# Sliding-window attention layer: second query group's head sums of squares moved to GpSimd, with the ScalarE softmax order and the TensorE x transposes rearranged around it

A Trainium2 kernel in raw Bass, reviewed for correctness before it was run.

## The reference

~~~python
import jax, jax.numpy as jnp
from jax import lax
import numpy as np
D_MODEL = 1024
BATCH = 1
SEQ = 256
DEPTH = 2
RMS_EPS = 1e-6
L2_EPS = 1e-6
NEG_INF = -1e30
DN_HEADS = 4
DN_HEAD_DIM = 128
DN_WIDTH = DN_HEADS * DN_HEAD_DIM
DN_CONV = 4
DN_CHUNK = 64
SC_GROUPS = 4
SC_WIDTH = SC_GROUPS * 128
SC_CONV = 3
SWA_Q_HEADS = 16
SWA_KV_HEADS = 2
SWA_HEAD_DIM = 64
SWA_WINDOW = 128
SWA_BLOCK = 128
FFN_DIM = 3584
N_EXPERTS = 8
TOP_K = 2
EXPERT_DIM = 3584
EVEN_IN_SIZES = (DN_WIDTH, DN_WIDTH, DN_WIDTH,
                 DN_WIDTH,
                 DN_HEADS, DN_HEADS,
                 SC_WIDTH, SC_WIDTH, SC_WIDTH)
EVEN_IN = sum(EVEN_IN_SIZES)
EVEN_MIX = DN_WIDTH + SC_WIDTH
ODD_IN_SIZES = (SWA_Q_HEADS * SWA_HEAD_DIM, SWA_KV_HEADS * SWA_HEAD_DIM, SWA_KV_HEADS * SWA_HEAD_DIM)
ODD_IN = sum(ODD_IN_SIZES)
ODD_MIX = SWA_Q_HEADS * SWA_HEAD_DIM
kernel_name = "hybrid_deltanet_shortconv_swa_moe"
def rms_norm(x, w):
    xf = x.astype(jnp.float32)
    y = xf * lax.rsqrt(jnp.mean(xf * xf, axis=-1, keepdims=True) + RMS_EPS)
    return (y * w.astype(jnp.float32)).astype(x.dtype)
def l2_norm(x):
    xf = x.astype(jnp.float32)
    return xf * lax.rsqrt(jnp.sum(xf * xf, axis=-1, keepdims=True) + L2_EPS)
def split_cols(t, sizes):
    offs = np.cumsum(sizes)[:-1].tolist()
    return jnp.split(t, offs, axis=-1)
def causal_depthwise_conv(x, w):
    width, ch = w.shape
    return lax.conv_general_dilated(
        x, w[:, None, :].astype(x.dtype), window_strides=(1,),
        padding=[(width - 1, 0)], dimension_numbers=('NWC', 'WIO', 'NWC'),
        feature_group_count=ch)
def gated_delta_rule(q, k, v, g, beta):
    bsz, seqlen, nh, dk = q.shape
    dv = v.shape[-1]
    c = DN_CHUNK
    nc = seqlen // c
    def chunks(t):
        t = t.astype(jnp.float32).reshape((bsz, nc, c, nh) + t.shape[3:])
        return jnp.moveaxis(t, 3, 1)
    q, k, v, g, beta = (chunks(t) for t in (q, k, v, g, beta))
    q = q * (dk ** -0.5)
    g_cum = jnp.cumsum(g, axis=-1)
    causal = jnp.tril(jnp.ones((c, c), dtype=bool))
    strict = jnp.tril(jnp.ones((c, c), dtype=bool), k=-1)
    diff = g_cum[..., :, None] - g_cum[..., None, :]
    decay = jnp.where(causal, jnp.exp(jnp.where(causal, diff, 0.0)), 0.0)
    k_beta = k * beta[..., None]
    v_beta = v * beta[..., None]
    lower = jnp.where(strict, jnp.einsum('bhnid,bhnjd->bhnij', k_beta, k) * decay, 0.0)
    eye = jnp.broadcast_to(jnp.eye(c, dtype=jnp.float32), lower.shape)
    t_inv = lax.linalg.triangular_solve(lower, eye, left_side=True, lower=True,
                                        unit_diagonal=True)
    u = jnp.einsum('bhnij,bhnjd->bhnid', t_inv, v_beta)
    w = jnp.einsum('bhnij,bhnjd->bhnid', t_inv, k_beta * jnp.exp(g_cum)[..., None])
    q_dec = q * jnp.exp(g_cum)[..., None]
    attn = jnp.einsum('bhnid,bhnjd->bhnij', q, k) * decay
    k_dec = k * jnp.exp(g_cum[..., -1:] - g_cum)[..., None]
    g_end = jnp.exp(g_cum[..., -1])
    def step(state, xs):
        q_n, w_n, u_n, a_n, kd_n, ge_n = xs
        v_new = u_n - jnp.einsum('bhcd,bhde->bhce', w_n, state)
        o_n = (jnp.einsum('bhcd,bhde->bhce', q_n, state)
               + jnp.einsum('bhij,bhje->bhie', a_n, v_new))
        state = state * ge_n[..., None, None] + jnp.einsum('bhcd,bhce->bhde', kd_n, v_new)
        return state, o_n
    xs = tuple(jnp.moveaxis(t, 2, 0) for t in (q_dec, w, u, attn, k_dec, g_end))
    s0 = jnp.zeros((bsz, nh, dk, dv), jnp.float32)
    _, o = lax.scan(step, s0, xs)
    return jnp.transpose(o, (1, 0, 3, 2, 4)).reshape(bsz, seqlen, nh, dv)
def even_mixer(h, w_in, conv_qkv, a_log, dt_bias, o_norm, conv_sc, w_out):
    bsz, seqlen, _ = h.shape
    proj = jnp.einsum('bsd,de->bse', h, w_in)
    q, k, v, z, a, b, bg, cg, xin = split_cols(proj, EVEN_IN_SIZES)
    qkv = jax.nn.silu(causal_depthwise_conv(jnp.concatenate([q, k, v], axis=-1), conv_qkv))
    q, k, v = jnp.split(qkv, 3, axis=-1)
    hs = (bsz, seqlen, DN_HEADS, DN_HEAD_DIM)
    q = l2_norm(q.reshape(hs))
    k = l2_norm(k.reshape(hs))
    v = v.reshape(hs)
    beta = jax.nn.sigmoid(b.astype(jnp.float32))
    g = -jnp.exp(a_log.astype(jnp.float32)) * jax.nn.softplus(
        a.astype(jnp.float32) + dt_bias.astype(jnp.float32))
    o = gated_delta_rule(q, k, v, g, beta)
    o = rms_norm(o, o_norm) * jax.nn.silu(z.astype(jnp.float32).reshape(hs))
    o = o.reshape(bsz, seqlen, DN_WIDTH).astype(h.dtype)
    y_sc = bg * causal_depthwise_conv(cg * xin, conv_sc)
    mix = jnp.concatenate([o, y_sc], axis=-1)
    return jnp.einsum('bse,ed->bsd', mix, w_out)
def sliding_window_attention(q, k, v, sinks):
    bsz, seqlen, nq, hd = q.shape
    nkv = k.shape[2]
    grp = nq // nkv
    blk = SWA_BLOCK
    nb = seqlen // blk
    qb = q.reshape(bsz, nb, blk, nkv, grp, hd)
    pad = ((0, 0), (blk, 0), (0, 0), (0, 0))
    kp = jnp.pad(k, pad).reshape(bsz, nb + 1, blk, nkv, hd)
    vp = jnp.pad(v, pad).reshape(bsz, nb + 1, blk, nkv, hd)
    kw = jnp.concatenate([kp[:, :-1], kp[:, 1:]], axis=2)
    vw = jnp.concatenate([vp[:, :-1], vp[:, 1:]], axis=2)
    sink = sinks.astype(jnp.float32).reshape(nkv, grp)[None, :, :, None, None]
    qpos = jnp.arange(blk)[:, None] + blk
    kpos = jnp.arange(2 * blk)[None, :]
    rel = qpos - kpos
    band = (rel >= 0) & (rel < SWA_WINDOW)
    scale = hd ** -0.5
    def block(args):
        n, qn, kn, vn = args
        s = jnp.einsum('bqhgd,bkhd->bhgqk', qn, kn).astype(jnp.float32) * scale
        valid = band & (kpos + (n - 1) * blk >= 0)
        s = jnp.where(valid, s, NEG_INF)
        m = jnp.maximum(jnp.max(s, axis=-1, keepdims=True), sink)
        p = jnp.exp(s - m)
        denom = jnp.sum(p, axis=-1, keepdims=True) + jnp.exp(sink - m)
        pr = (p / denom).astype(vn.dtype)
        return jnp.einsum('bhgqk,bkhd->bqhgd', pr, vn)
    o = lax.map(block, (jnp.arange(nb), jnp.moveaxis(qb, 1, 0),
                        jnp.moveaxis(kw, 1, 0), jnp.moveaxis(vw, 1, 0)))
    return jnp.moveaxis(o, 0, 1).reshape(bsz, seqlen, nq, hd)
def odd_mixer(h, w_in, q_norm, k_norm, sinks, w_out):
    bsz, seqlen, _ = h.shape
    proj = jnp.einsum('bsd,de->bse', h, w_in)
    q, k, v = split_cols(proj, ODD_IN_SIZES)
    q = rms_norm(q.reshape(bsz, seqlen, SWA_Q_HEADS, SWA_HEAD_DIM), q_norm)
    k = rms_norm(k.reshape(bsz, seqlen, SWA_KV_HEADS, SWA_HEAD_DIM), k_norm)
    v = v.reshape(bsz, seqlen, SWA_KV_HEADS, SWA_HEAD_DIM)
    o = sliding_window_attention(q, k, v, sinks).reshape(bsz, seqlen, ODD_MIX)
    return jnp.einsum('bse,ed->bsd', o, w_out)
def swiglu(h, w1, w3, w2):
    a = jax.nn.silu(jnp.einsum('bsd,df->bsf', h, w1)) * jnp.einsum('bsd,df->bsf', h, w3)
    return jnp.einsum('bsf,fd->bsd', a, w2)
def moe_swiglu(h, w_router, w1, w3, w2):
    logits = jnp.einsum('bsd,de->bse', h, w_router).astype(jnp.float32)
    top_val, top_idx = lax.top_k(logits, TOP_K)
    top_gate = jax.nn.softmax(top_val, axis=-1)
    gates = jnp.sum(jax.nn.one_hot(top_idx, N_EXPERTS, dtype=jnp.float32)
                    * top_gate[..., None], axis=-2).astype(h.dtype)
    y = jnp.zeros_like(h)
    for e in range(N_EXPERTS):
        y = y + gates[..., e:e + 1] * swiglu(h, w1[e], w3[e], w2[e])
    return y
def setup_inputs(seed: int = 0) -> dict:
    key = jax.random.key(seed)
    ks = iter(jax.random.split(key, 32))
    f32 = jnp.float32
    ne = (DEPTH + 1) // 2
    no = DEPTH // 2
    def dense(shape, fan_in):
        return jax.random.normal(next(ks), shape, f32) * (fan_in ** -0.5)
    def gain(shape):
        return 1.0 + 0.05 * jax.random.normal(next(ks), shape, f32)
    x = jax.random.normal(next(ks), (BATCH, SEQ, D_MODEL), f32)
    a_init = jax.random.uniform(next(ks), (ne, DN_HEADS), f32, 1.0, 16.0)
    dt = jnp.exp(jax.random.uniform(next(ks), (ne, DN_HEADS), f32,
                                    float(np.log(1e-3)), float(np.log(1e-1))))
    return {
        "x": x,
        "ev_norm1": gain((ne, D_MODEL)),
        "ev_w_in": dense((ne, D_MODEL, EVEN_IN), D_MODEL),
        "ev_conv_qkv": dense((ne, DN_CONV, 3 * DN_WIDTH), DN_CONV),
        "ev_a_log": jnp.log(a_init),
        "ev_dt_bias": dt + jnp.log(-jnp.expm1(-dt)),
        "ev_o_norm": gain((ne, DN_HEAD_DIM)),
        "ev_conv_sc": dense((ne, SC_CONV, SC_WIDTH), SC_CONV),
        "ev_w_out": dense((ne, EVEN_MIX, D_MODEL), EVEN_MIX),
        "ev_norm2": gain((ne, D_MODEL)),
        "ev_ffn_w1": dense((ne, D_MODEL, FFN_DIM), D_MODEL),
        "ev_ffn_w3": dense((ne, D_MODEL, FFN_DIM), D_MODEL),
        "ev_ffn_w2": dense((ne, FFN_DIM, D_MODEL), FFN_DIM),
        "od_norm1": gain((no, D_MODEL)),
        "od_w_in": dense((no, D_MODEL, ODD_IN), D_MODEL),
        "od_q_norm": gain((no, SWA_HEAD_DIM)),
        "od_k_norm": gain((no, SWA_HEAD_DIM)),
        "od_sinks": 0.5 * jax.random.normal(next(ks), (no, SWA_Q_HEADS), f32),
        "od_w_out": dense((no, ODD_MIX, D_MODEL), ODD_MIX),
        "od_norm2": gain((no, D_MODEL)),
        "od_router": dense((no, D_MODEL, N_EXPERTS), D_MODEL),
        "od_moe_w1": dense((no, N_EXPERTS, D_MODEL, EXPERT_DIM), D_MODEL),
        "od_moe_w3": dense((no, N_EXPERTS, D_MODEL, EXPERT_DIM), D_MODEL),
        "od_moe_w2": dense((no, N_EXPERTS, EXPERT_DIM, D_MODEL), EXPERT_DIM),
    }
def reference(x, ev_norm1, ev_w_in, ev_conv_qkv, ev_a_log, ev_dt_bias, ev_o_norm,
              ev_conv_sc, ev_w_out, ev_norm2, ev_ffn_w1, ev_ffn_w3, ev_ffn_w2,
              od_norm1, od_w_in, od_q_norm, od_k_norm, od_sinks, od_w_out, od_norm2,
              od_router, od_moe_w1, od_moe_w3, od_moe_w2):
    for layer in range(DEPTH):
        i = layer // 2
        if layer % 2 == 0:
            x = x + even_mixer(rms_norm(x, ev_norm1[i]), ev_w_in[i], ev_conv_qkv[i],
                               ev_a_log[i], ev_dt_bias[i], ev_o_norm[i], ev_conv_sc[i],
                               ev_w_out[i])
            x = x + swiglu(rms_norm(x, ev_norm2[i]), ev_ffn_w1[i], ev_ffn_w3[i], ev_ffn_w2[i])
        else:
            x = x + odd_mixer(rms_norm(x, od_norm1[i]), od_w_in[i], od_q_norm[i],
                              od_k_norm[i], od_sinks[i], od_w_out[i])
            x = x + moe_swiglu(rms_norm(x, od_norm2[i]), od_router[i], od_moe_w1[i],
                               od_moe_w3[i], od_moe_w2[i])
    return x
_drawn_inputs = setup_inputs
def setup_inputs(seed=0):
    import zlib
    import numpy as np
    out = dict(_drawn_inputs(seed))
    spreads = {}
    factors = {'od_q_norm': 2.837, 'od_k_norm': 2.747, 'od_sinks': 16.594}
    for name, (base, spread) in spreads.items():
        noise = np.random.default_rng([zlib.crc32(name.encode()), seed]).standard_normal(out[name].shape)
        drawn = base * np.exp(spread * noise) if base else spread * noise
        out[name] = __import__('jax').numpy.asarray(drawn.astype(out[name].dtype))
    for name, factor in factors.items():
        out[name] = (out[name] * factor).astype(out[name].dtype)
    return out
~~~

## The kernel before

This version passed the check below.

Parts that the change does not touch are left out, as marked.

~~~python
from contextlib import ExitStack
import numpy as np
import concourse.bass as bass
from concourse import mybir
F32 = mybir.dt.float32
F32R = mybir.dt.float32r
I32 = mybir.dt.int32
U32 = mybir.dt.uint32
ALU = mybir.AluOpType
ACT = mybir.ActivationFunctionType
AX = mybir.AxisListType
P = 128
D = 1024
T = 256
TT = T // P
KD = D // P
H = 4
GW = 512
F = 3584
NF = F // GW
FC = GW // P
NE = 8
CAP = 3 * P // 4
PASSES = -(-T // CAP)
QH, KVH, HD = 16, 2, 64
GRP = QH // KVH
UNIT = KD * GW
HALF = UNIT // 2
NS = 3
EPS = 1e-6
NEG = -1e30
LEVELS = 6
# ... lines 33 to 36 left out
U_ROUTER = U_OUT1 + 2
U_MOE = U_ROUTER + 1
U_PASS = 3 * NF * NE
EVEN_COL = {U_Q: 0, U_K: 512, U_V: 1024, U_Z: 1536, U_BG: 2056, U_CG: 2568, U_XIN: 3080}
C_ID, C_UI, C_US, C_ONE, C_IOTA, C_TOK, C_MAIN = 0, 128, 256, 384, 512, 640, 642
C_LEV = C_MAIN
C_MASK = C_LEV + (LEVELS + 1) * B64
C_ALL = C_MASK + 2 * P
ARENA = 10304
# ... lines 46 to 64 left out
def build_program(nc, a, out):
    with ExitStack() as ctx:
        def sb(name, shape, dt=F32):
            return ctx.enter_context(nc.sbuf_tensor(name, shape, dt))
        def sem(names):
            return [ctx.enter_context(nc.semaphore(n)) for n in names.split()]
# ... lines 71 to 81 left out
        xn_rows = nc.dram_tensor("xn_rows", (T, D), F32, kind="Internal").ap()
# ... lines 83 to 106 left out
        Q, K, V = ar(0, H, T), ar(1024, H, T), ar(2048, H, T)
        conv_in = [ar(3072 + H * (3 + T) * n, H, 3 + T) for n in range(3)]
        sq = [ar(6180, H, T), ar(3072, H, T)]
        KN = ar(3072, 2, H, P)
# ... lines 111 to 122 left out
        HALVES = (slice(0, B64), slice(B64, P))
# ... lines 124 to 160 left out
        ps = [ctx.enter_context(nc.psum_tensor(f"ps{n}", [P, GW], F32)) for n in range(8)]
# ... lines 162 to 177 left out
        QUARTERS = [slice(n * UNIT // 4, (n + 1) * UNIT // 4) for n in range(4)]
# ... lines 179 to 182 left out
        TURN = {0: ps[0:4], 1: ps[4:8], 2: ps[0:4], 3: ps[4:8]}
        ADDED = {1: (out_added, 0), 2: (y_added, 0), 3: (out_added, 4)}
# ... lines 185 to 198 left out
        def split_hi(act, u, s, n, size=UNIT, halves=(0, 1)):
# ... lines 200 to 202 left out
            for h in halves:
                part = slice(h * size // 2, (h + 1) * size // 2)
                act.copy(whi[s][:, part], raw[s][:, part]).then_inc(hi_ready, 1)
        def split_lo(dve, u, s, size=UNIT, halves=(0, 1)):
            for h in halves:
# ... lines 208 to 213 left out
        def lo_u(dve, u, size=UNIT):
            split_lo(dve, u, u % NS, size)
        def product(pe, to, lhi, llo, rhi, rlo, first, last):
            pe.matmul(to, lhi, rhi, start=first, stop=False)
            pe.matmul(to, lhi, rlo, start=False, stop=False)
            return pe.matmul(to, llo, rhi, start=False, stop=last)
        def tokens_by_columns(pe, u, to, tile, n=GW, s=None, left=None, fresh=None):
            s = u % NS if s is None else s
            lh, ll = left or (hThi[:, :, tile * P:tile * P + P], hTlo[:, :, tile * P:tile * P + P])
# ... lines 223 to 252 left out
        def dve_root(dve, n, link):
            dve.wait_ge(n_sq, TT + 4 * n)
            link(dve.tensor_tensor(ss, parts[:, 0], parts[:, 1], ALU.add))
            dve.tensor_scalar(ss, ss, 1.0 / D, EPS, ALU.mult, ALU.add).then_inc(n_ms, 1)
            dve.wait_ge(n_rt, n + TT)
            link(dve.reciprocal(rs, rs))
            dve.nop().then_inc(rs_ready, 1)
        def pe_turn_x(pe, n, h):
            for t in range(TT):
                pe.wait_ge(*added(n, h, t))
# ... lines 263 to 272 left out
        def dve_first_norm(dve, link):
            for t in range(TT):
                col = slice(t, t + 1)
                dve.wait_ge(n_sq, t + 1)
                dve.tensor_scalar(ss[:, col], ss[:, col], 1.0 / D, EPS, ALU.mult, ALU.add).then_inc(n_ms, 1)
                dve.wait_ge(n_rt, t + 1)
                link(dve.reciprocal(rs[:, col], rs[:, col]))
# ... lines 280 to 348 left out
        def dve_aT(dve, g, at=0):
            dve.wait_ge(aThi_ready, g)
            dve.tensor_tensor(aTlo[:, at, :, 0:CAP], by_slot(TP[0]), aThi[:, at, :, 0:CAP].bitcast(F32),
                              ALU.subtract).then_inc(aTlo_ready, 1)
        def pe_up(pe, u, s, to):
            tokens_by_columns(pe, u, to[:, :], 0, s=s, left=(hThi[:, :, 0:P], hTlo[:, :, 0:P])).then_inc(unit_used, 1)
        def pe_turn(pe, g):
            pe.wait_ge(a_ready, g + 1)
            for c in range(FC):
                ins = pe.transpose(by_slot(TP[0])[:, c, :], actf[0:CAP, 0, c * P:c * P + P], ident[0:CAP, 0:CAP])
            ins.then_inc(aT_ps, 1)
        def down(pe, to, s, half, first, last, at=0):
            wh, wl = band(whi[s], FC, D), band(wlo[s], FC, D)
            n = slice(half * GW, half * GW + GW)
            for c in range(FC):
                ins = product(pe, to, aThi[:, at, c], aTlo[:, at, c], wh[:, c, n], wl[:, c, n],
                              first and c == 0, last and c == FC - 1)
            return ins
        (pads, wab_hi, wab_lo, ab_done, proj_taken, gates_in, gates_exp, g_ready, gc_ps,
         conv_done, silu_done, l2_sq, l2_ps, l2_ms, l2_rt, row_ready, row_ps, eG_ready,
         diff_ready, dec_exp, nat_ps, nat_ready, kk_ps, kk_taken, qdec_ready, tri_init, aoff_ready,
         m1_ps, m1_ready, upd_ps, T_ready, B_ready, u_ps, u_ready, s1_ps, s1_ready, ws_ps, vnew_ready,
         o_ps, o_sq, o_ssq, o_ms, o_rt, mix_ready, mix_hi, mix_lo, x_ps, x_ready, b_ps, B_last, z_half, delta_done) = sem(
            "pads wab_hi wab_lo ab_done proj_taken gates_in gates_exp g_ready gc_ps "
            "conv_done silu_done l2_sq l2_ps l2_ms l2_rt row_ready row_ps eG_ready "
# ... lines 374 to 376 left out
        PROJ = [ps[4:6], ps[6:8], ps[0:2]]
        O = [ps[4], ps[6]]
        OUT0 = [(ps[3], ps[0]), (ps[1], ps[2])]
        SUMS, ROWS = ps[7], (ps[5], ps[4])
        ab_chan = ar(9400 + KD * 2 * H, T)[0:2 * H]
        ab_rows, = sem("ab_rows")
        BANKS = [0, 1, 0, 1, 0, 1, 2]
        PAIR = [slice(0, 2), slice(2, 4)]
        NAT = [4, 5, 2, 3]
        BLOCKS = [(t, b) for t in range(TT) for b in range(2)]
        def pair_of(bank):
            return bank[:, 0:2 * B64].rearrange("p (h i) -> p h i", i=B64)
        def four(bank):
            return bank[:, 0:H * B64].rearrange("p (h i) -> p h i", i=B64)
        brow_taken, tap_ready = sem("brow_taken tap_ready")
        def even_sync(sp):
            for t in range(TT):
# ... lines 394 to 403 left out
        def even_scalar(act):
# ... lines 405 to 412 left out
            act_turned(act, 0, 1)
            for n, part in enumerate(QUARTERS):
                act.wait_ge((first_rows, raw_full[U_Q])[n // 2], 16)
                act.copy(whi[U_Q][:, part], raw[U_Q][:, part]).then_inc(*((q_hi, 1) if n < 3 else (hi_ready, 2)))
            for u in (U_K, U_V):
                hi_u(act, u)
# ... lines 419 to 505 left out
        def even_vector(dve):
# ... lines 507 to 517 left out
            dve_turned(dve, 0, 1)
            for n, part in enumerate(QUARTERS):
                dve.wait_ge(*((q_hi, n + 1) if n < 3 else (hi_ready, 2)))
                dve.tensor_tensor(wlo[U_Q][:, part], raw[U_Q][:, part], whi[U_Q][:, part].bitcast(F32),
                                  ALU.subtract).then_inc(*((q_lo, 1) if n < 3 else (lo_ready, 2)))
            dve.wait_ge(ab_done, 1)
# ... lines 524 to 584 left out
            dve.wait_ge(l2_ps, 1)
            dve.tensor_scalar(rr, ps[0][:, 64:64 + 4 * H].rearrange("p (a t h) -> p a t h", a=2, t=TT), EPS, None,
                              ALU.add).then_inc(l2_ms, 1)
            dve.wait_ge(lo_ready, 2 * U_Z + 2)
# ... lines 589 to 676 left out
            for t in range(TT):
                dve.wait_ge(o_ssq, t + 1)
                link(dve.tensor_tensor(om[:, t, :], SUMS[:, t * H:t * H + H], so2[:, t, :], ALU.mult))
                dve.tensor_scalar(om[:, t, :], om[:, t, :], EPS, None, ALU.add).then_inc(o_ms, 1)
                x = Q[:, :, t * P:t * P + P]
                link(dve.scalar_tensor_tensor(x, heads(O[t]), onorm, zs[:, :, t * P:t * P + P], ALU.mult, ALU.mult))
# ... lines 683 to 707 left out
        def even_tensor(pe):
# ... lines 709 to 722 left out
            def project(n, cs=range(H)):
# ... lines 724 to 727 left out
                for c in cs:
                    ch = slice(c * P, c * P + P)
                    to = pairs(PROJ[BANKS[n]][c // 2])[:, c % 2, :]
                    for k in range(KD):
                        if u != U_Q and c == 0 and k % 4 == 0:
                            pe.wait_ge(lo_ready, 2 * u + k // 4 + 1)
                        if (u, c) == (U_Q, 0) and k % 2 == 0:
                            pe.wait_ge(*((q_lo, k // 2 + 1) if k < 6 else (lo_ready, 2)))
                        ins = product(pe, to, wh[:, k, ch], wl[:, k, ch], hThi[:, k, :], hTlo[:, k, :],
                                      k == 0, k == KD - 1)
                    if (n, c) == (6, 1):
# ... lines 739 to 892 left out
            for h in range(2):
                for t in range(TT):
                    ins = project_out(h, t, range(H))
                    ins.then_inc(*((delta_done, 1) if (h, t) == (1, 1) else ((out_ps, unit_used)[t], 1)))
            pe_turn_x(pe, 1, 0)
            project_out(1, 1, range(H, KD)).then_inc(unit_used, 1)
        u0, n0 = U_FFN, U_FFN // NS
# ... lines 900 to 903 left out
        FIRST_TURN = ps[6:8]
        YQ = [(t, h) for h in range(2) for t in range(TT)]
# ... lines 906 to 980 left out
        def dense_tensor(pe):
            def up(u, s, to, free=None):
                for t in range(TT):
                    if free is not None:
                        pe.wait_ge(aTlo_ready, free + t + 1)
                    ins = tokens_by_columns(pe, u, to[t][:, :], t, s=s)
                ins.then_inc(unit_used, 1)
            def up_first(t, ks):
# ... lines 989 to 1012 left out
            up_first(0, low)
            pe_turn_x(pe, 1, 1)
            up_first(1, low)
            up_first(0, high)
            up_first(1, high).then_inc(unit_used, 1)
            up(u0 + 1, 1, H3)
            def step(i, first=False):
                w1, w3, w2 = unit_of(i)
                pe.wait_ge(sil_ready, 2 * i)
                up(w1, 2, H1, None if first else 2 * i - 2)
                pe.wait_ge(a_ready, 2 * i)
                if first:
                    turn(0, FIRST_TURN)
                up(w3, 0, H3)
                pe.wait_ge(lo_ready, 2 * w2 + 2)
                for h in range(2):
                    down_part(i - 1, 1, 0, h, first, False)
                turn(i)
                for h in range(2):
                    ins = down_part(i - 1, 1, 1, h, first, False)
                ins.then_inc(unit_used, 1)
            step(1, True)
            with pe.Fori(2, NF) as i:
                step(i)
            pe.wait_ge(lo_ready, 2 * down_unit(NF - 1) + 2)
            for n, (t, h) in enumerate(YQ):
                ins = down_part(NF - 1, 2, t, h, False, True)
                ins.then_inc(y_done if n < 3 else unit_used, 1)
                if n == 2:
                    pe_turn_x(pe, 2, 0)
        (qkv_ps, qkv_taken, h_sq, h_ms, h_rt, k_ready, qT_ps, qT_ready, kT_ready, sc_ps, neg_max,
         p_ready, pT_ps, pT_ready, pT_late, av_ps, es_in, es_exp, recip_ready, recip_ps, recip_taken, ao_ready, aoT_hi, aoT_lo, mask_ready) = sem(
            "qkv_ps qkv_taken h_sq h_ms h_rt k_ready qT_ps qT_ready kT_ready sc_ps neg_max "
            "p_ready pT_ps pT_ready pT_late av_ps es_in es_exp recip_ready recip_ps recip_taken ao_ready aoT_hi aoT_lo mask_ready")
        QK = QH + KVH
        def place(h):
            return 2 * (h % 2) + h // 2
        GROUPS = [(QH * HD, 2 * KVH * HD, slice(QH, QK)), (0, GW, slice(0, QH // 2)), (GW, GW, slice(QH // 2, QH))]
        QBANK = [7, 6, 0, 1]
        BLOCK = [(0, 0), (1, 0), (0, 1), (1, 1)]
        def group(j):
            t, b = BLOCK[j // 2]
            return t, 2 * b + j % 2
        mask_r, ident_r = aThi[:, 0, 0:2], aThi[:, 1, 0]
        neg_sinks = smax[0]
        OT, RECIP = ps[6], ps[7]
        recip_cols = ar(4608, 4, P)
        OUT = [ps[0:2], ps[2:4]]
        def ao(m):
            t, b = BLOCK[m]
            return qkv[:, t, b * GW:b * GW + GW].rearrange("p (c i) -> p c i", c=4)
        def ao_place(m):
            t, b = BLOCK[m]
            return slice(4 * b, 4 * b + 4), slice(t * P, t * P + P)
        KV_PS = [ps[4], ps[6]]
        def squared(c, t, hs):
            return hsq[:, t, hs] if c < 2 else ar(8448 + 1024 * t, QH // 2, HD)
        def heads_of(t, hs):
            return qkv[:, t, hs.start * HD:hs.stop * HD].rearrange("p (h d) -> p h d", d=HD)
        def odd_sync(sp):
            for u in (U_OUT1, U_OUT1 + 1, U_ROUTER):
                load(sp, u, u % NS, *odd_unit(u))
            first_loads(sp, U_MOE, moe_col(w1m, 0), moe_col(w3m, 0))
        def odd_scalar(act):
            act.dma_start(masks, a["consts"][:, C_MASK:C_ALL].rearrange("p (a i) -> p a i", a=2)).then_inc(mask_in, 16)
            act_turned(act, 2, 1)
            act_square(act, 2, 1, 1)
            act_root(act, 2)
            hi_u(act, U_IN1 + 2)
            act.wait_ge(rs_ready, 2)
            def take_turned(b):
                act.wait_ge(qT_ps, b + 2)
                act.activation(qT[:, 2 * b:2 * b + 2, :], pairs(ps[QBANK[b]]), ACT.Copy, scale=qgain).then_inc(qT_ready, 1)
            act.wait_ge(mask_in, 16)
            act.copy(mask_r, masks).then_inc(mask_ready, 1)
            act.copy(ident_r, ident).then_inc(mask_ready, 1)
            def head_root(c):
                hs = GROUPS[c][2]
                act.wait_ge(h_ms, c + 1)
                act.activation(hrs[:, :, hs], hss[:, :, hs], ACT.Sqrt, scale=float(HD) if c else 1.0).then_inc(h_rt, 1)
            late = U_OUT1 + 1
            def exps(j, four=range(4)):
                t, g = group(j)
                keys = P * (1 + t)
                if j >= 2:
                    act.wait_ge(pT_ps, j - 1)
                act.wait_ge(neg_max, j + 1)
                for h in four:
                    hh = 4 * g + h
                    at, to = (h // 2) * keys, place(h) * keys
                    act.activation(prob[j % 2][:, to:to + keys], ps[2 * (j % 2) + h % 2][:, at:at + keys], ACT.Exp,
                                   scale=hrs[:, t, hh:hh + 1], bias=nmax[t][:, hh:hh + 1], accum_out=rsum[t][:, hh:hh + 1]).then_inc(p_ready, 1)
                if j % 2 and 3 in four:
                    hs = slice(4 * g - 4, 4 * g + 4)
                    act.wait_ge(es_in, j // 2 + 1)
                    act.activation(esink[t][:, hs], esink[t][:, hs], ACT.Exp).then_inc(es_exp, 1)
            for c, (col, n, hs) in enumerate(GROUPS):
                for t in range(TT):
                    if t == 0:
# ... lines 1112 to 1116 left out
                    if (c, t) == (1, 0):
                        hi_u(act, U_OUT1)
                    if (c, t) == (2, 0):
                        exps(0)
                        exps(1)
                act.wait_ge(qkv_taken, 2 * c + 2)
                for t in range(TT):
                    act.activation(squared(c, t, hs), heads_of(t, hs), ACT.Square).then_inc(h_sq, 1)
                if c == 1:
                    split_hi(act, late, late % NS, late // NS, halves=(0,))
                if c < 2:
                    head_root(c)
                if c == 1:
                    take_turned(0)
                    take_turned(1)
                    split_hi(act, late, late % NS, late // NS, halves=(1,))
            def turned_late(j):
                act.wait_ge(pT_ps, j + 1)
                act.wait_ge(av_ps, j - 1)
                act.copy(probT[j % 2][:, 4:8, :], ps[5][:, :].rearrange("p (c i) -> p c i", c=4)).then_inc(pT_late, 1)
            def take_recips(m):
                act.wait_ge(recip_ps, m + 1)
                act.wait_ge(ao_ready, m)
                act.copy(recip_cols, heads(RECIP)).then_inc(recip_taken, 1)
            def out_hi(m):
                ks, tok = ao_place(m)
                act.wait_ge(ao_ready, m + 1)
                act.copy(hThi[:, ks, tok], ao(m)).then_inc(aoT_hi, 1)
            exps(2)
            take_recips(0)
            exps(3, (0, 1))
            act.wait_ge(h_ms, 3)
            turned_late(2)
            exps(3, (2, 3))
            head_root(2)
            act.activation(rcol, rcol, ACT.Exp)
            turned_late(3)
            exps(4)
            out_hi(0)
            take_recips(1)
            exps(5)
            out_hi(1)
            hi_u(act, U_ROUTER, KD * NE)
            exps(6)
            take_recips(2)
            exps(7, (0, 1))
            turned_late(6)
            exps(7, (2, 3))
            out_hi(2)
            turned_late(7)
            take_recips(3)
            out_hi(3)
            act.dma_start(route_gain, a["od_norm2"].to_broadcast([P, D])).then_inc(gain_in, 16)
            hi_u(act, U_MOE)
            for t in range(TT):
                act_square(act, 3, 0, t)
            act_square(act, 3, 1, 0)
            act.wait_ge(unit_used, U_ROUTER)
            act_turned(act, 3, 0)
        def odd_vector(dve):
            link = linker(dve)
            dve_turned(dve, 2, 1)
            dve_root(dve, 2, link)
            lo_u(dve, U_IN1 + 2)
# ... lines 1181 to 1184 left out
            def maxima(j):
                t, g = group(j)
                keys = P * (1 + t)
                dve.wait_ge(sc_ps, j + 1)
                hs = slice(4 * g, 4 * g + 4)
                for b in range(2):
                    x = ps[2 * (j % 2) + b][:, 0:2 * keys].rearrange("p (h k) -> p h k", h=2)
                    dve.tensor_reduce(smax[1][:, hs].rearrange("p (m b) -> p b m", b=2)[:, b], x, AX.X,
                                      ALU.max).then_inc(dve_step, 1)
                steps["dve"] += 2
                dve.wait_ge(dve_step, steps["dve"])
                link(dve.scalar_tensor_tensor(nmax[t][:, hs], smax[1][:, hs], -1.0, hrs[:, t, hs], ALU.mult, ALU.mult))
                dve.tensor_tensor(nmax[t][:, hs], nmax[t][:, hs], neg_sinks[:, hs], ALU.min).then_inc(neg_max, 1)
            def turned(j):
                dve.wait_ge(pT_ps, j + 1)
# ... lines 1200 to 1203 left out
            def recips(m):
                t, b = BLOCK[m]
                hs = slice(8 * b, 8 * b + 8)
                dve.wait_ge(p_ready, 8 * (m + 1))
                dve.wait_ge(es_exp, m + 1)
                link(dve.tensor_tensor(rsum[t][:, hs], rsum[t][:, hs], esink[t][:, hs], ALU.add))
                link(dve.reciprocal(rsum[t][:, hs], rsum[t][:, hs]))
                if m == 2:
                    dve.wait_ge(qT_ps, 5)
                dve.tensor_copy(ao(m).rearrange("p c (h d) -> p (c h) d", h=2),
                                along(rsum[t][:, hs], HD)).then_inc(recip_ready, 1)
            def outputs(m):
                dve.wait_ge(recip_taken, m + 1)
# ... lines 1217 to 1223 left out
            def sink_terms(m):
                t, b = BLOCK[m]
                hs = slice(8 * b, 8 * b + 8)
                dve.wait_ge(neg_max, 2 * m + 2)
                dve.tensor_tensor(esink[t][:, hs], sinks[:, hs], nmax[t][:, hs], ALU.add).then_inc(es_in, 1)
            def head_squares(c):
                hs = GROUPS[c][2]
                for t in range(TT):
                    dve.wait_ge(h_sq, TT * c + t + 1)
                    dve.tensor_reduce(hss[:, t, hs], squared(c, t, hs), AX.X, ALU.add).then_inc(dve_step, 1)
                steps["dve"] += TT
                dve.wait_ge(dve_step, steps["dve"])
                dve.tensor_scalar(hss[:, :, hs], hss[:, :, hs], 1.0 / HD, EPS, ALU.mult, ALU.add).then_inc(h_ms, 1)
            def head_factors(c):
                hs = GROUPS[c][2]
                dve.wait_ge(h_rt, c + 1)
                link(dve.reciprocal(hrs[:, :, hs], hrs[:, :, hs]))
            head_squares(0)
            head_factors(0)
            for t in range(TT):
                x = heads_of(t, GROUPS[0][2])
                link(dve.tensor_tensor(x, x, along(hrs[:, t, QH:QK], HD), ALU.mult))
                for m in range(2):
                    dve.tensor_tensor(kdup[:, t, :, m, :], x, over_heads(knw, KVH), ALU.mult).then_inc(k_ready, 1)
            lo_u(dve, U_OUT1)
            dve.wait_ge(qT_ps, 1)
            dve.tensor_copy(kT, pairs(ps[6])).then_inc(kT_ready, 1)
            head_squares(1)
            head_factors(1)
            late = U_OUT1 + 1
            split_lo(dve, late, late % NS, halves=(0,))
            maxima(0)
            maxima(1)
            sink_terms(0)
            split_lo(dve, late, late % NS, halves=(1,))
            for j in range(8):
                if j % 2:
                    recips(j // 2)
                turned(j)
                if j == 2:
                    take_turned(2)
                    take_turned(3)
                    head_factors(2)
                if j + 2 < 8:
                    maxima(j + 2)
                if j % 2 and j > 1:
                    out_lo(j // 2 - 1)
                if j == 6:
                    lo_u(dve, U_ROUTER, KD * NE)
                if j == 1:
                    head_squares(2)
                if j % 2:
                    if j < 7:
                        sink_terms(j // 2 + 1)
                    outputs(j // 2)
            out_lo(3)
            for n in range(4):
                if n == 3:
                    lo_u(dve, U_MOE)
                t, h = divmod(n, 2)
                dve.wait_ge((out_ps, unit_used)[t], (3 + h, U_OUT1 + h + 1)[t])
                x = xres[:, t, h * GW:h * GW + GW]
                dve.tensor_tensor(x, x, OUT[t][h][:, :], ALU.add).then_inc(out_added, 1)
            dve_turned(dve, 3, 0)
        def odd_tensor(pe):
            pe_turn_x(pe, 2, 1)
            def turn_q(b):
                for k in (2 * b, 2 * b + 1):
                    for t in range(TT):
                        ins = pe.transpose(pairs(ps[QBANK[b]])[:, k % 2, t * P:t * P + P],
                                           qkv[:, t, k * P:k * P + P], ident)
                ins.then_inc(qT_ps, 1)
            def keys_values():
                s, n = U_IN1 % NS, GROUPS[0][1]
                wh, wl = band(whi[s], KD, n), band(wlo[s], KD, n)
                for b in range(4):
                    pe.wait_ge(lo_ready, 2 * U_IN1 + b // 2 + 1)
                    pe.wait_ge(hT_ready, 8 + b + 1)
                    for t in range(TT):
                        tok = slice(t * P, t * P + P)
                        for k in (2 * b, 2 * b + 1):
                            ins = product(pe, KV_PS[t][:, 0:n], hThi[:, k, tok], hTlo[:, k, tok], wh[:, k], wl[:, k],
                                          k == 0, k == KD - 1)
                        if b == 3:
                            ins.then_inc((qkv_ps, unit_used)[t], 1)
            def scores(j):
                t, g = group(j)
                keys = P * (1 + t)
                m = mask_r[:, 1 - t:2].rearrange("p a i -> p (a i)")
                for b in range(2):
                    pe.matmul(ps[2 * (j % 2) + b][:, 0:2 * keys].rearrange("p (h k) -> p h k", h=2), ident_r,
                              over_heads(m, 2), start=True, stop=False)
                for h in range(4):
                    hh = 4 * g + h
                    rows = slice(HD * (hh % 2), HD * (hh % 2) + HD)
                    at = (h // 2) * keys
                    ins = pe.matmul(ps[2 * (j % 2) + h % 2][:, at:at + keys], qT[rows, hh // 2, t * P:t * P + P],
                                    kT[rows, hh // GRP, 0:keys], start=False, stop=h >= 2)
                ins.then_inc(sc_ps, 1)
            def queries(t, ks):
                s, tok = (U_IN1 + 2) % NS, slice(t * P, t * P + P)
                wh, wl = band(whi[s], KD, GW), band(wlo[s], KD, GW)
                for k in ks:
                    ins = product(pe, ps[4 + t][:, :], hThi[:, k, tok], hTlo[:, k, tok], wh[:, k], wl[:, k],
                                  k == 0, k == KD - 1)
                return ins
            for c, (col, n, hs) in enumerate(GROUPS):
                if c == 0:
                    keys_values()
                if c == 2:
                    pe.wait_ge(lo_ready, 2 * (U_IN1 + 2) + 2)
                    queries(0, range(KD // 2))
                    pe.wait_ge(kT_ready, 1)
                    pe.wait_ge(qkv_taken, 4)
                    turn_q(0)
                    turn_q(1)
# ... lines 1340 to 1364 left out
            def values(j):
                t, g = group(j)
                b, part = g // 2, 2 * (g % 2)
                pe.wait_ge(pT_ready, j + 1)
                if t:
# ... lines 1370 to 1373 left out
                for kb in range(1 + t):
                    v = qkv[:, kb, (QK + b) * HD:(QK + b + 1) * HD]
                    for odd in range(2):
                        ins = pe.matmul(heads(OT)[HD * odd:HD * odd + HD, part:part + 2, :], v,
                                        pT[:, 2 * odd:2 * odd + 2, kb], start=kb == 0, stop=kb == t)
                ins.then_inc(av_ps, 1)
# ... lines 1380 to 1416 left out
            project_out(1, 1, range(KD // 2))
            pe_turn_x(pe, 3, 0)
            project_out(1, 1, range(KD // 2, KD)).then_inc(unit_used, 1)
        (rt_in, rt_exp, rank_in, rank_ps, flag_ready, sel_ready, ix_ps, ix_ready, xn_out, xg_in, xg_ps, gate_ready, xghi_ready,
         xglo_ready, ys_ready, sc_sent, rcol_ready) = sem(
            "rt_in rt_exp rank_in rank_ps flag_ready sel_ready ix_ps ix_ready xn_out xg_in xg_ps gate_ready xghi_ready "
            "xglo_ready ys_ready sc_sent rcol_ready")
        FIRST, GATHER = [ps[4], ps[7]], [H1[1], H3[1]]
        G0 = 2 * NF + 1
        second = sm(468, TT)
        by_expert = Psel[0:NE].rearrange("p t i -> p (t i)")
        rt_rows, rt_ps, first_sil, sil_ps = sem("rt_rows rt_ps first_sil sil_ps")
        old_in, y_half = sem("old_in y_half")
        sil_slots = actf[0:CAP, 1, :]
        def slots_of(t):
# ... lines 1432 to 1444 left out
        def experts_sync(sp):
# ... lines 1446 to 1474 left out
            sp.nop()
        def experts_gpsimd(pool):
            pool.wait_ge(out_added, 8)
            pool.dma_start(out_t, xres[:, :, :]).then_inc(sc_sent, 16)
            pool.wait_ge(xn_ready, 2 * TT)
            pool.dma_start(xn_rows.rearrange("(t p) d -> p t d", p=P), xn).then_inc(xn_out, 16)
            def gather(n):
                pool.wait_ge(ix_ready, n + 1)
                pool.wait_ge(xg_ps, n)
                if n == 1:
                    pool.wait_ge(xn_out, 16)
                pool.indirect_dma_start(xg[0:CAP], None, xn_rows, bass.IndirectOffsetOnAxis(
                    ap=slot_tok[0:CAP, n:n + 1], axis=0)).then_inc(xg_in, 16)
            def scatter_add(n):
                pool.wait_ge(ys_ready, 2 * n + 2)
                pool.wait_ge(sc_sent, 16 * n + 16)
                taken = min(CAP, T - CAP * (n // NE))
                pool.indirect_dma_start(out[0], bass.IndirectOffsetOnAxis(ap=slot_tok[0:taken, n:n + 1], axis=0),
                                        ys[0:taken], None, compute_op=ALU.add).then_inc(sc_sent, 16)
            def gather_sums(n):
                pool.wait_ge(xg_ps, n + 1)
                pool.wait_ge(sc_sent, 16 * n + 16)
                pool.indirect_dma_start(xg[0:CAP], None, out[0], bass.IndirectOffsetOnAxis(
                    ap=slot_tok[0:CAP, n:n + 1], axis=0)).then_inc(old_in, 16)
            def scatter(n):
                pool.wait_ge(ys_ready, 2 * n + 2)
                taken = min(CAP, T - CAP * (n // NE))
                pool.indirect_dma_start(out[0], bass.IndirectOffsetOnAxis(ap=slot_tok[0:taken, n:n + 1], axis=0),
                                        ys[0:taken], None).then_inc(sc_sent, 16)
            def moe(n0):
# ... lines 1505 to 1511 left out
            moe(0)
            pool.wait_ge(flag_ready, 1)
            more = pool.value_load(flag[0:1, 0:1], min_val=0, max_val=1)
            with pool.If(more == 1):
                for q in range(1, PASSES):
                    moe(NE * q)
                pool.wait_ge(sc_sent, 16 * PASSES * NE + 16)
            pool.wait_ge(sc_sent, 16 * NE + 16)
        def experts_scalar(act):
            act_turned(act, 3, 1)
# ... lines 1522 to 1730 left out
        def experts_tensor(pe):
            pe_turn_x(pe, 3, 1)
            def dense(t, ks):
                wh, wl = band(whi[0], KD, GW), band(wlo[0], KD, GW)
# ... lines 1735 to 1840 left out
                    gather_silu()
                    pe.wait_ge(xglo_ready, 2)
                    pe_up(pe, u + 1, 1, H3[0])
                else:
                    index(q, 0)
                    turn_in(n0)
                    pe.wait_ge(xglo_ready, 2 * n0 + 2)
                    pe_up(pe, u, 0, H1[0])
                    pe_up(pe, u + 1, 1, H3[0])
                expert(q, 0)
                with pe.Fori(1, NE - 1) as e:
                    expert(q, e)
                expert(q, NE - 1)
                down_product(tiles(q, NE, -1), expert_down_unit(q, NE - 1), 2, False, True, at=1, half=y_half)
            moe(0)
            pe.wait_ge(flag_ready, 1)
            more = pe.value_load(flag[0:1, 0:1], min_val=0, max_val=1)
            with pe.If(more == 1):
                for q in range(1, PASSES):
                    moe(q)
            pe.nop()
        with nc.Block() as block:
            @block.sync
            def _(sp):
                even_sync(sp)
                dense_sync(sp)
                odd_sync(sp)
                experts_sync(sp)
            @block.gpsimd
            def _(pool):
                experts_gpsimd(pool)
            @block.scalar
            def _(act):
                even_scalar(act)
                dense_scalar(act)
                odd_scalar(act)
                experts_scalar(act)
            @block.vector
            def _(dve):
                even_vector(dve)
                dense_vector(dve)
                odd_vector(dve)
                experts_vector(dve)
            @block.tensor
            def _(pe):
                even_tensor(pe)
                dense_tensor(pe)
                odd_tensor(pe)
                experts_tensor(pe)
_INS = ["x", "ev_w_in", "ev_w_out", "ev_ffn_w1", "ev_ffn_w3", "ev_ffn_w2", "od_w_in", "od_w_out", "od_norm2", "od_router", "od_moe_w1", "od_moe_w3", "od_moe_w2"]
def layout(inputs):
    arrays = {n: np.ascontiguousarray(inputs[n]) for n in _INS}
    row = lambda v: np.broadcast_to(np.asarray(v).reshape(1, -1), (P, np.asarray(v).size))
    arrays["params"] = np.ascontiguousarray(np.concatenate([
        row(inputs["ev_a_log"]), row(inputs["ev_dt_bias"]), np.asarray(inputs["ev_o_norm"]).reshape(P, 1),
        np.tile(np.asarray(inputs["od_q_norm"]).reshape(-1, 1), (2, 1)), np.zeros((P, 2), np.float32),
        np.asarray(inputs["ev_conv_qkv"])[0].reshape(4, 3 * H, P).transpose(2, 1, 0).reshape(P, 12 * H),
        np.asarray(inputs["ev_conv_sc"])[0].reshape(3, H, P).transpose(2, 1, 0).reshape(P, 3 * H),
        row(inputs["od_k_norm"]), row(inputs["od_sinks"])], axis=1))
    gains = np.stack([np.asarray(inputs[n]).reshape(KD, P).T for n in ("ev_norm1", "ev_norm2", "od_norm1", "od_norm2")], axis=1)
    wab = np.asarray(inputs["ev_w_in"])[0][:, 4 * GW:4 * GW + 2 * H].reshape(KD, P, 2 * H).transpose(1, 0, 2)
# ... lines 1902 to 1904 left out
def kernel(**inputs):
# ... lines 1906 to 1909 left out
    aps = {n: nc.dram_tensor(f"in_{n}", v.shape, F32, kind="ExternalInput").ap() for n, v in arrays.items()}
    out = nc.dram_tensor("out", (1, T, D), F32, kind="ExternalOutput").ap()
# ... lines 1912 to 1915 left out
~~~

## The change

The sums of squares for query heads 8 to 15 leave the busy Vector engine. GpSimd folds the squared tile in place by halving, six adds from width 64 to 1, then applies the mean and epsilon and raises `h_ms` for the ScalarE root. ScalarE can then take the late half of the transposed probabilities one head earlier. The second half of the x transposes is issued after the first block of the key/value projection, so TensorE starts that projection sooner.

~~~diff
--- before.py
+++ after.py
@@ -1043,8 +1043,9 @@
         (qkv_ps, qkv_taken, h_sq, h_ms, h_rt, k_ready, qT_ps, qT_ready, kT_ready, sc_ps, neg_max,
          p_ready, pT_ps, pT_ready, pT_late, av_ps, es_in, es_exp, recip_ready, recip_ps, recip_taken, ao_ready, aoT_hi, aoT_lo, mask_ready) = sem(
             "qkv_ps qkv_taken h_sq h_ms h_rt k_ready qT_ps qT_ready kT_ready sc_ps neg_max "
             "p_ready pT_ps pT_ready pT_late av_ps es_in es_exp recip_ready recip_ps recip_taken ao_ready aoT_hi aoT_lo mask_ready")
+        h_sum, = sem("h_sum")
         QK = QH + KVH
         def place(h):
             return 2 * (h % 2) + h // 2
         GROUPS = [(QH * HD, 2 * KVH * HD, slice(QH, QK)), (0, GW, slice(0, QH // 2)), (GW, GW, slice(QH // 2, QH))]
@@ -1072,8 +1073,20 @@
         def odd_sync(sp):
             for u in (U_OUT1, U_OUT1 + 1, U_ROUTER):
                 load(sp, u, u % NS, *odd_unit(u))
             first_loads(sp, U_MOE, moe_col(w1m, 0), moe_col(w3m, 0))
+        def odd_gpsimd(pool):
+            hs = GROUPS[2][2]
+            part = ar(ARENA - 2048, TT, 1024)[:, :, 192:192 + GW].rearrange("p t (h d) -> p t h d", d=HD)
+            pool.wait_ge(h_sq, TT * 3)
+            for n in range(6):
+                w = HD >> (n + 1)
+                if n:
+                    pool.wait_ge(h_sum, n)
+                to = part[:, :, :, 0:w] if n < 5 else hss[:, :, hs].unsqueeze(3)
+                pool.tensor_tensor(to, part[:, :, :, 0:w], part[:, :, :, w:2 * w], ALU.add).then_inc(h_sum, 1)
+            pool.wait_ge(h_sum, 6)
+            pool.tensor_scalar(hss[:, :, hs], hss[:, :, hs], 1.0 / HD, EPS, ALU.mult, ALU.add).then_inc(h_ms, 1)
         def odd_scalar(act):
             act.dma_start(masks, a["consts"][:, C_MASK:C_ALL].rearrange("p (a i) -> p a i", a=2)).then_inc(mask_in, 16)
             act_turned(act, 2, 1)
             act_square(act, 2, 1, 1)
@@ -1143,12 +1156,11 @@
                 act.wait_ge(ao_ready, m + 1)
                 act.copy(hThi[:, ks, tok], ao(m)).then_inc(aoT_hi, 1)
             exps(2)
             take_recips(0)
-            exps(3, (0, 1))
-            act.wait_ge(h_ms, 3)
+            exps(3, (0,))
             turned_late(2)
-            exps(3, (2, 3))
+            exps(3, (1, 2, 3))
             head_root(2)
             act.activation(rcol, rcol, ACT.Exp)
             turned_late(3)
             exps(4)
@@ -1269,10 +1281,8 @@
                 if j % 2 and j > 1:
                     out_lo(j // 2 - 1)
                 if j == 6:
                     lo_u(dve, U_ROUTER, KD * NE)
-                if j == 1:
-                    head_squares(2)
                 if j % 2:
                     if j < 7:
                         sink_terms(j // 2 + 1)
                     outputs(j // 2)
@@ -1285,9 +1295,8 @@
                 x = xres[:, t, h * GW:h * GW + GW]
                 dve.tensor_tensor(x, x, OUT[t][h][:, :], ALU.add).then_inc(out_added, 1)
             dve_turned(dve, 3, 0)
         def odd_tensor(pe):
-            pe_turn_x(pe, 2, 1)
             def turn_q(b):
                 for k in (2 * b, 2 * b + 1):
                     for t in range(TT):
                         ins = pe.transpose(pairs(ps[QBANK[b]])[:, k % 2, t * P:t * P + P],
@@ -1305,8 +1314,10 @@
                             ins = product(pe, KV_PS[t][:, 0:n], hThi[:, k, tok], hTlo[:, k, tok], wh[:, k], wl[:, k],
                                           k == 0, k == KD - 1)
                         if b == 3:
                             ins.then_inc((qkv_ps, unit_used)[t], 1)
+                    if b == 0:
+                        pe_turn_x(pe, 2, 1)
             def scores(j):
                 t, g = group(j)
                 keys = P * (1 + t)
                 m = mask_r[:, 1 - t:2].rearrange("p a i -> p (a i)")
@@ -1867,8 +1878,9 @@
                 odd_sync(sp)
                 experts_sync(sp)
             @block.gpsimd
             def _(pool):
+                odd_gpsimd(pool)
                 experts_gpsimd(pool)
             @block.scalar
             def _(act):
                 even_scalar(act)
~~~

## The check

The check is the build for the chip, then a run in the instruction-level simulator with its race detector on. The run must end, and the outputs must be finite and agree with the reference within bounds. The ways it can end:

A. it passes
B. a data race: two accesses to the same memory (SBUF, PSUM or DRAM) that nothing orders, a PSUM bank conflict among them
C. a semaphore race: a wait that different increments can meet, or an increment or clear that is not ordered with a wait and can change what the wait sees
D. deadlock or hang: instructions wait on each other for ever, whether the build finds the cycle, the simulator stops, or the run times out
E. NaN or inf turns up in an output or on the way
F. wrong values: finite, but they differ from the reference by more than the check allows
G. a read of memory that was never written or still holds another tile's data, or an access out of bounds
H. the build refuses the kernel: no space, an operand or instruction that the hardware rules do not allow, or a check of the builder such as low-precision accumulation
I. the chip stops the program with an error

## The review, before the run

**GpSimd fold, addresses.** `ar(ARENA - 2048, TT, 1024)[:, :, 192:192 + GW]` starts at 8256 + 192 = 8448 and steps 1024. That is exactly `squared(2, t) = ar(8448 + 1024 * t, ...)`, and the unsliced `ar(ARENA - 2048, TT, 1024)` ends at ARENA = 10304. Widths 32, 16, 8, 4, 2, 1 sum all 64 columns. For `n < 5` each output equals its first input element for element, so working in place is sound. Operands have three free dims, `[2, 8, w]`, and none is in PSUM. `unsqueeze(3)` gives the matching `[2, 8, 1]`.

**GpSimd order.** Each step waits for the previous one through `h_sum`, and the final `tensor_scalar` waits for 6. The start waits for `h_sq` = 6, which is three groups times two tiles, all incremented by ScalarE. Safe.

**`h_ms` with two producers.** Vector gives 1 and 2, GpSimd gives 3. ScalarE waits for 2 in `head_root(1)` before it squares group 2, and GpSimd needs those squares. The third increment therefore cannot meet an earlier wait. Safe.

**`hss`.** GpSimd writes columns 8 to 15, Vector columns 0 to 7 and 16 to 17. `head_root(2)` still waits for `h_ms` 3. Safe.

**Moved `pe_turn_x(pe, 2, 1)`.** Key/value blocks 0 and 1 need `hT_ready` 9 and 10, which come from the first half. Blocks 2 and 3 need the half being turned, and it is issued after block 0, so no cycle appears. `TURN[2]` is `ps[0:4]` and the open sums are in `ps[4]` and `ps[6]`. Those two were dense output banks. If they hold half 0 of each tile, the y_added waits of `pe_turn_x(2, 0)` free them. `FIRST_TURN = ps[6:8]` and the tile order in `step` agree with that, but the definition is not shown.

**ScalarE order.** `exps(3, (0,))` and `exps(3, (1, 2, 3))` still cover four heads. The `es_exp` branch fires once. `turned_late(2)` needs `pT_ps` 3 and `av_ps` 1, neither of which needs the later heads of `exps(3)`. No deadlock.

**Least trusted: the deleted `act.wait_ge(h_ms, 3)` before `turned_late(2)`.** `head_root(2)` carries its own wait for the same value, so the old extra wait must have protected what came between them.

`turned_late(2)` writes `probT[0][:, 4:8, :]`, 512 words. The group-2 squares are two 512-word pieces 1024 apart. That is the shape of the late halves of two 1024-word `probT` buffers, which tile 0 leaves unused because it has only one key block.

The sizes fit too:
- qkv 2560 and qT 2048 reach 4608, where `recip_cols` sits.
- 512 for `recip_cols`, 512 for kT and 256 for masks reach 5888.
- Two `prob` buffers reach 7936.
- `probT[0]` would then be 7936 to 8960, with its late half at 8448, and `probT[1]`'s late half at 9472.

These are the addresses of `squared(2, 0)` and `squared(2, 1)`.

After the change GpSimd reads and rewrites 8448 to 8960 while ScalarE may copy transposed probabilities there. The waits before that copy come from TensorE (`pT_ps`, `av_ps`, `recip_ps`) and Vector (`neg_max`, `ao_ready`). The scores for j = 2 and 3 use heads 0 to 7, so none of these depends on group 2's sums. `h_sum` is waited on only by GpSimd, and `h_ms` 3 only by `head_root(2)`, now after the copy.

Nothing orders the two engines. GpSimd being quick in practice would not satisfy a race detector. `turned_late(3)` follows `head_root(2)` and stays safe. The one doubt is that the `probT` base address is inferred, not shown.

Chances: A 20%, B 69%, C 2%, D 2%, E 1%, F 2%, G 1%, H 3%, I 0%.

Forecast: B

## The result

The version failed with a data race.

~~~text
RaceCondition: Single-core race (core 0)
WRITE(arena) without proper synchronization with prior op READ(arena) which is Pool instruction #6, but this WRITE is only synchronized with Pool instructions through #4.
Prior Instruction I-725 :  PL TensorTensor wait:S[h_sq]>=6 out=[dt.float32@arena_set+8448:[[10304, 128], [1024, 2], [64, 8], [1, 32]]] in=[dt.float32@arena_set+8448:[[10304, 128], [1024, 2], [64, 8], [1, 32]], dt.float32@arena_set+8480:[[10304, 128], [1024, 2], [64, 8], [1, 32]]] op=AluOpType.add  update:S[h_sum]++1
Current Instruction I-1438 : ACT TensorCopy wait:S[av_ps]>=1 out=[dt.float32@arena_set+8448:[[10304, 128], [1, 512]]] in=[dt.float32@ps5_set:[[512, 128], [1, 512]]]  update:S[pT_late]++1
~~~

## The repair

A later version passed the same check. Against the failing version:

~~~diff
--- before.py
+++ after.py
@@ -1152,18 +1152,19 @@
                 act.wait_ge(ao_ready, m)
                 act.copy(recip_cols, heads(RECIP)).then_inc(recip_taken, 1)
             def out_hi(m):
                 ks, tok = ao_place(m)
                 act.wait_ge(ao_ready, m + 1)
                 act.copy(hThi[:, ks, tok], ao(m)).then_inc(aoT_hi, 1)
             exps(2)
             take_recips(0)
             exps(3, (0,))
+            act.wait_ge(h_ms, 3)
             turned_late(2)
             exps(3, (1, 2, 3))
             head_root(2)
             act.activation(rcol, rcol, ACT.Exp)
             turned_late(3)
             exps(4)
             out_hi(0)
             take_recips(1)
             exps(5)
~~~

## Why

**Bytes.** `odd_gpsimd` folds the squares of query heads 8 to 15 in place. Its view `ar(ARENA - 2048, TT, 1024)[:, :, 192:192 + GW]` starts at 10304 - 2048 + 192 = 8448, and its second tile starts 1024 later at 9472. Each tile holds 8 heads of 64 words, 512 in all. The first add, `n = 0` with `w = 32`, reads offsets 0 and 32 of every head. That matches the prior instruction: it waits for `S[h_sq]>=6` and reads at 8448 and 8480.

The current instruction is an ACT copy from `ps5` that writes `arena_set+8448`, 512 words, after `S[av_ps]>=1`, and then raises `pT_late`. In `turned_late(j)` the wait is `av_ps` at least `j - 1`, so this is `turned_late(2)`. The late half of `probT[0]` therefore occupies exactly the bytes of tile 0's squares.

**Order.** ScalarE squares group 2, which brings `h_sq` to 6. It then runs `exps(2)`, `take_recips(0)`, `exps(3, (0,))` and `turned_late(2)`. The waits on that path are on TensorE (`pT_ps`, `av_ps`, `recip_ps`) and Vector (`neg_max`, `ao_ready`). The scores involved are those of heads 0 to 7, which do not need group 2's sums.

GpSimd signals the fold's progress through two semaphores only. `h_sum` is waited on only by GpSimd. `h_ms` 3 is waited on by `head_root(2)`, which comes after the copy. The change had deleted `act.wait_ge(h_ms, 3)` from just before `turned_late(2)`. So the copy is known to follow Pool instructions through #4, while the fold's first add is #6.

The deleted wait mattered in the earlier version as well. There Vector reduced the same squares in `head_squares(2)` at `j == 1`, after `maxima(3)`. The wait held the copy back until those reads were done.

**Repair.** The only changed line puts `act.wait_ge(h_ms, 3)` back, now between `exps(3, (0,))` and `turned_late(2)`. The third increment of `h_ms` comes from GpSimd's `tensor_scalar`, issued after `pool.wait_ge(h_sum, 6)`. When the count is reached, all six adds have finished, and with them every read and write of the squares. The copy then follows every access of the fold, so this is a cure and not a silenced check. It also covers `turned_late(3)`, which comes later on the same engine.

The wait makes no cycle. The fold needs only `h_sq` 6, and ScalarE raises that before it reaches the wait.

The move of the sums to GpSimd, the split of `exps(3)` and the moved `pe_turn_x(pe, 2, 1)` all stay in the passing version. None of them alone was the fault. The same wait inside `head_root(2)` is now already satisfied when reached.

**Not settled.** The message names the first fold add only. The later adds touch the same bytes, and nothing in the failing version orders them before the copy either. The declaration of `probT` is left out; the message fixes the address of `probT[0]`'s late half, and the one of `probT[1]` is inferred. What Pool instructions #1 to #5 are is not shown. Neither is how long ScalarE now stalls at the restored wait.

## On a chip

It could do harm on a chip: the Trainium skill's page "Trainium Architecture — The Big Picture" says that engines run in parallel, meet only through semaphores, and that unsynchronised access to the same memory is a real hazard. A late fold would take probabilities for squares in heads 8 to 15 of tile 0, and its partial sums could overwrite probabilities that TensorE then uses. Whether GpSimd would ever be late enough was not measured; ScalarE has several activations to do before the copy.

## The review in hindsight

The review forecast B and named the two accesses the tool reported, GpSimd's fold and the copy in `turned_late(2)`, though not which add of the fold. The deciding step was to ask what the deleted wait had been for: "`head_root(2)` carries its own wait for the same value, so the old extra wait must have protected what came between them." Only `turned_late(2)` and the last two heads of `exps(3)` stood between them, which left the write of `probT[0]` as the first to examine; `exps(3)` was already writing its own `prob[1]` before the wait.

It then rebuilt the arena layout from the sizes of `qkv`, `qT`, `recip_cols`, `kT`, the masks and the two `prob` buffers, and placed the late half of `probT[0]` at 8448. The tool's `arena_set+8448`, 512 words, confirms that address. It also listed every wait ahead of the copy by producer and found none that carried the fold's completion. It said openly that the base address was inferred.

The parts it called safe (`h_sum`, `h_ms` with two producers, the moved `pe_turn_x`) remain in the version that passed.

## What to carry to other kernels

When a change deletes a wait that looks like a duplicate of a later one, list every instruction between the two places and find which buffer the earlier wait guarded. A wait that delivers a result may also be the only thing that frees the storage its producer was reading. When work moves to another engine, check each later writer of its scratch bytes for a wait that cannot be met before this engine's last access has finished. In a hand-laid arena, compare addresses, since buffers with different names can share the same words.
